# A change to a kernel

A Trainium2 kernel in raw Bass. Each change is traced through the code before it is run; then its result is given, and at the end why.

## The inputs

From the reference program:

~~~python
D_MODEL = 1024
BATCH = 1
SEQ = 256
DEPTH = 1
SSD_D_INNER = 1024
SSD_HEAD_DIM = 64
SSD_HEADS = SSD_D_INNER // SSD_HEAD_DIM
SSD_GROUPS = 2
SSD_STATE = 128
SSD_CONV = 4
SSD_CHUNK = 128
SSD_CONV_DIM = SSD_D_INNER + 2 * SSD_GROUPS * SSD_STATE
ATTN_HEAD_DIM = 128
ATTN_HEADS_PER_GROUP = 4
DILATED_GROUPS = ((128, 1), (512, 4), (2048, 16))
ATTN_HEADS = ATTN_HEADS_PER_GROUP * len(DILATED_GROUPS)
ATTN_WIDTH = ATTN_HEADS * ATTN_HEAD_DIM
ATTN_OUT_WIDTH = ATTN_HEADS_PER_GROUP * ATTN_HEAD_DIM
POOL_WINDOWS = (2, 4, 8, 16)
POOL_WIDTH = 1024
POOL_GROUP_WIDTH = POOL_WIDTH // len(POOL_WINDOWS)
N_BRANCHES = 3
D_FF = 4 * D_MODEL
EPS = 1e-6
IN_SIZES = (SSD_D_INNER, SSD_CONV_DIM, SSD_HEADS, ATTN_WIDTH, ATTN_WIDTH, ATTN_WIDTH, POOL_WIDTH, N_BRANCHES * D_MODEL)
IN_WIDTH = SSD_D_INNER + SSD_CONV_DIM + SSD_HEADS + 3 * ATTN_WIDTH + POOL_WIDTH + N_BRANCHES * D_MODEL
DEPTH_2 = 2
HEAD_DIM = 64
A_Q_HEADS = 8
A_KV_HEADS = 2
WINDOW = 128
N_BUCKETS = 32
def setup_inputs(seed=0):
    out = dict(first_inputs(seed))
    for name, value in second_inputs(seed + 1).items():
        if name != "x":
            out[name + "_2"] = value
    return out
def setup_inputs(seed=0):
    import zlib
    import numpy as np
    out = dict(_drawn_inputs(seed))
    spreads = {}
    factors = {'conv_b': 8.0,
     'd_skip': 6.009,
     'ssd_norm_w': 3.493,
     'q_norm_w': 7.292,
     'k_norm_w': 6.938,
     'pool_scale': 3.257,
     'rel_bias_2': 3.86,
     'norm_mix_w_2': 5.2,
     'norm_ffn_w_2': 6.277,
     'final_norm_w_2': 25.036,
     'attn_sinks_2': 48.611,
     'dn_norm_w_2': 8.0,
     'lru_conv_b_2': 39.894,
     'lru_gate_a_b_2': 200.0,
     'lru_gate_x_b_2': 64.0,
     'moe_router_b_2': 28.536}
    for name, (base, spread) in spreads.items():
        noise = np.random.default_rng([zlib.crc32(name.encode()), seed]).standard_normal(out[name].shape)
        drawn = base * np.exp(spread * noise) if base else spread * noise
        out[name] = jnp.asarray(drawn.astype(out[name].dtype))
    for name, factor in factors.items():
        out[name] = (out[name] * factor).astype(out[name].dtype)
    return out
~~~

## The kernel

This version passes the check below. Parts that the changes do not touch are left out, as marked.

~~~python
import math
from contextlib import ExitStack
import numpy as np
import concourse.bass as bass
from concourse import mybir
P = 128
F32 = mybir.dt.float32
F32R = mybir.dt.float32r
ACT = mybir.ActivationFunctionType
ALU = mybir.AluOpType
AX = mybir.AxisListType
D = 1024
S = 256
KT = D // P
TT = S // P
# ... lines 16 to 22 left out
F_EXPERT = 3584
EXPERTS = 8
ROUNDS = TT * EXPERTS
# ... lines 26 to 114 left out
        self.steps = 0
# ... lines 116 to 119 left out
        for pieces, kt, n, steps in chunks:
# ... lines 121 to 134 left out
def make_plan(w):
    plan = Plan()
# ... lines 137 to 142 left out
    def down(name, a, rows, steps=1):
# ... lines 144 to 176 left out
    gate, up = w["ffn_w_gate_2"][0], w["ffn_w_up_2"][0]
# ... lines 178 to 199 left out
class Lane:
    def __init__(self, eng, step):
        self.eng, self.step, self.count, self.last = eng, step, {}, None
    def __call__(self, ins, sem=None):
        sem = sem or self.step
        ins.then_inc(sem, 1)
        self.count[sem.name] = self.count.get(sem.name, 0) + 1
        self.last = (sem, self.count[sem.name])
    def settle(self):
        self.eng.wait_ge(*self.last)
# ... lines 210 to 212 left out
AS_, AP_, APT, AOT = 13312, 14848, 16384, 17920
PU, PP, PM = 4096, 6144, 8192
# ... lines 215 to 221 stand in the diff
DVB, DKBG, DKDEC = WRAW, WRAW + 1024, WRAW + 2048
DLQ, DDEC, DEGB = 10240, T5_OFF, WQ
# ... lines 224 to 230 left out
LH = LOUT
# ... lines 232 to 237 left out
OT_LOW, PM_LOW, YT_LOW, MIXT = (1152, 1408, 1664, 18944), 11776, SZ, SXX
# ... lines 239 to 243 left out
SLAB_PART = SLAB // 2
SUMS_AT = {2: 5, 4: 1}
def build(nc, w, consts_dram, const_at, out, scratch):
    with ExitStack() as ctx:
        def sb(name, *shape):
            return ctx.enter_context(nc.sbuf_tensor(name, [P, *shape], F32))
        sems = {}
        def sem(name):
            if name not in sems:
                sems[name] = ctx.enter_context(nc.semaphore(name))
            return sems[name]
# ... lines 255 to 258 left out
        gain = sb("gain", D)
# ... lines 260 to 264 left out
        small = sb("small", 640)
        rounds = ctx.enter_context(nc.sbuf_tensor("rounds", [P, 3 + 2 * TT], mybir.dt.int32))
        slot_of = sb("slot_of", TT, ROUNDS + 1)
        h_low = ctx.enter_context(nc.sbuf_tensor("h_low", [P, KT, S], F32R))
        with ExitStack() as early:
            part_high = early.enter_context(nc.sbuf_tensor("part_high", [P, HIGHS, PART], F32R))
            slab, ada, arena_t, ring, hT = (
                early.enter_context(nc.sbuf_tensor(name, [P, *shape], F32))
# ... lines 273 to 275 left out
        with ExitStack() as rounded:
            _, arena_split, ring_low, h_high = (
                rounded.enter_context(nc.sbuf_tensor(name, [P, *shape], F32R))
# ... lines 279 to 283 left out
        AR = alloc_views(arena_split)
        def split_sb(name, *shape):
            return ctx.enter_context(nc.sbuf_tensor(name, [P, *shape], F32R))
# ... lines 287 to 289 left out
        hidden_hl = split_sb("hidden_hl", 2, F_EXPERT // P, P)
        h_split = h_high, h_low
        assert 5 * HALF + 2 * (KT + F_EXPERT // P) * P <= HIGHS * PART + 2 * SLAB + XN
        ps = ctx.enter_context(nc.psum_tensor("ps", [P, 8, 512], F32))
        A = alloc_views(arena_t)
        slab_a = A(SLAB_AT, 3, 2 * D)
        slab_b = slab[:].rearrange("p a n -> p (a n)").rearrange("p (a n) -> p a n", n=D)
        TABLES = {"pool": ("pool_first0", "dist00", POOL_AT), "dist": ("dist00", "bucket_line", DIST_AT)}
        def con(name):
            o, n = const_at[name]
            return consts[:, o:o + n]
        def table(name):
            first, _, at = TABLES[name[:4]]
            o, n = const_at[name]
            return arena_t[:, at + o - const_at[first][0]:at + o - const_at[first][0] + n]
        def split_views(q):
            chunk, k0, k1 = plan.parts[q]
# ... lines 307 to 316 left out
        plan = make_plan(w)
# ... lines 318 to 323 left out
        ssd_ident16, ssd_causal16 = (arena_t[:, SMASK + 64 * i:SMASK + 64 * i + 64].bitcast(mybir.dt.bfloat16)
                                     for i in range(2))
# ... lines 326 to 335 stand in the diff
        def cd_tile(x_, k):
            return cd_tiles(x_, k, k + 1)
# ... lines 338 to 343 left out
        lin_done = sem("lin_done")
# ... lines 345 to 348 left out
        out_written = sem("out_written")
# ... lines 350 to 352 left out
        GU = F_EXPERT // 512
        E_CHUNKS = 3 * GU
        E_STEPS = 2 * E_CHUNKS
        def half_of(m):
            return landing(m), w_high[:, m % 3, :], w_low[:, m % 2, :]
# ... lines 358 to 360 left out
        def landing(m):
            p = half_at(m)
            if p == 2 * RING:
                return hT[:].rearrange("p k s -> p (k s)")
# ... lines 365 to 371 stand in the diff
        def _(sp):
            for t in range(TT):
                sp.dma_start(x[:, t, :], w["x"][0, t * P:(t + 1) * P, :]).then_inc(x_in, 16)
            sp.dma_start(consts[:, 0:n_early], consts_dram[:, 0:n_early]).then_inc(sem("consts_in"), 16)
            o, n = const_at["bucket_line"]
            sp.dma_start(A(BUCKET_AT, n)[0:33, :], consts_dram[0:33, o:o + n]).then_inc(sem("bias_in"), 16)
            sp.dma_start(A(REL_AT, 8)[0:32, :], w["rel_bias_2"]).then_inc(sem("bias_in"), 16)
# ... lines 379 to 385 left out
            for i, (pieces, kt, n, _) in enumerate(plan.chunks):
# ... lines 387 to 390 left out
                if i == 2 * RING + 1:
                    sp.dma_start(consts[:, n_early:n_const], consts_dram[:, n_early:n_const]).then_inc(rows_in, 16)
                    for name in SPREAD:
                        sp.dma_start(spr(name), w[name].broadcast_to([P, SPREAD[name][1]])).then_inc(rows_in, 16)
                    sp.dma_start(router[:], w["moe_router_w_2"][0].rearrange("(k p) e -> p k e", p=P)
                                 ).then_inc(rows_in, 16)
                if i == plan.stage["ffn"][0] + RING:
                    for at, name in ((LRU_A, "lru_gate_a_w_2"), (LRU_X, "lru_gate_x_w_2")):
                        sp.dma_start(A(at, KT, P), w[name][0].rearrange("n i j -> i n j")).then_inc(sem("tables_in"), 16)
                for name, stage in (("dist", "v"), ("pool", "pool_mix")):
                    if i == plan.stage[stage][0]:
                        first, end, at = TABLES[name]
                        a, b = const_at[first][0], const_at[end][0]
# ... lines 404 to 410 stand in the diff
                    sp.wait_ge(lin_done, lin0("ff2") + 8)
                    sp.dma_start(A(T5_OFF, 8, 256), skew).then_inc(sem("bias_in"), 16)
                for off, src in pieces:
                    m = src.shape[1] * src.shape[2]
                    dst = ring[:, i % RING, off:off + m].rearrange("p (k n) -> p k n", n=src.shape[2])
                    sp.dma_start(dst, src).then_inc(w_landed[i % RING], 16)
            down_rows = moe_down.rearrange("e f d -> (e f) d")
            def expert_half(e, m):
                if m < 4 * GU:
# ... lines 420 to 428 left out
                    sp.wait_ge(sem("low_ready"), e * E_STEPS + (before * E_STEPS + m - HALVES + 1))
# ... lines 430 to 434 left out
            sp.wait_ge(sem("routed"), 1)
            expert_half(0, 2 * RING)
            expert_weights(0, 0, HALVES)
            with sp.Fori(1, EXPERTS) as e:
                expert_weights(0, e)
            sp.wait_ge(sem("vector2"), 6)
            more = sp.value_load(rounds[0:1, 1:2], min_val=0, max_val=EXPERTS)
            with sp.If(more > 0):
                with sp.Fori(0, EXPERTS) as e:
# ... lines 444 to 452 stand in the diff
            uses[i % RING] += len(pieces)
# ... lines 454 to 459 left out
        def _(pool):
            first = ada_w[0].rearrange("(p k) n -> p k n", p=P)
# ... lines 462 to 497 left out
                    pool.wait_ge(sem("operand_ready"), OPERAND_READY["beta_decay"])
# ... lines 499 to 508 left out
            four = slice(0, 4)
            pool.wait_ge(sem("gathered_ready"), 1)
            nc.gpsimd.tensor_copy(tokens_hl[:, 0, four], A(EG, KT, P)[:, four]).then_inc(sem("tokens_high"), 1)
            pool.wait_ge(sem("tokens_high"), 1)
            nc.gpsimd.tensor_tensor(tokens_hl[:, 1, four], A(EG, KT, P)[:, four], tokens_hl[:, 0, four].bitcast(F32),
                                    ALU.subtract).then_inc(sem("tokens_low"), 1)
# ... lines 515 to 531 stand in the diff
                i = plan.stage[name][0] + c
                pieces, kt, n, _ = plan.chunks[i]
# ... lines 534 to 549 left out
            def parts_of(name, c):
                i = plan.stage[name][0] + c
                n = plan.chunks[i][2]
                for q in plan.parts_of[i]:
                    _, k0, k1 = plan.parts[q]
                    _, high, low = split_views(q)
# ... lines 556 to 581 left out
            def token_part(name, c, i, outs, terms=TERMS):
                chunk = plan.stage[name][0] + c
                q = plan.parts_of[chunk][i]
                _, k0, k1 = plan.parts[q]
# ... lines 586 to 715 left out
            pe.wait_ge(sem("operand_ready"), OPERAND_READY["line_lhs"])
# ... lines 717 to 857 left out
            pe.wait_ge(sem("operand_ready"), OPERAND_READY["dtA"])
            pe.matmul(ps[:, 5, 0:32], con("until"), small[:, 32:64], start=True, stop=True)
            pe.matmul(ps[:, 5, 32:48], con("after"), dtA[:, 0, :], start=True, stop=True).then_inc(sem("product_done"), 1)
# ... lines 861 to 885 left out
                pe.wait_ge(sem("operand_ready"), OPERAND_READY[f"y_normed{t}"])
# ... lines 887 to 889 left out
                mm.then_inc(sem("product_done"), 1)
# ... lines 891 to 899 left out
            mm.then_inc(sem("product_done"), 1)
# ... lines 901 to 908 left out
            mm.then_inc(sem("product_done"), 1)
            token_part("z", 0, 3, z0)
            pe.wait_ge(sem("operand_ready"), OPERAND_READY["xs_taken"])
            token_part("z", 1, 0, z1)
            pe.wait_ge(sem("operand_ready"), OPERAND_READY["ssd_inputs"])
# ... lines 914 to 917 left out
            mm.then_inc(sem("product_done"), 1)
# ... lines 919 to 925 left out
            mm.then_inc(sem("product_done"), 1)
# ... lines 927 to 936 left out
                        pe.wait_ge(sem("operand_ready"), OPERAND_READY["yoff_out"])
# ... lines 938 to 949 left out
                pe.wait_ge(sem("operand_ready"), OPERAND_READY[f"mix_done{t}"])
# ... lines 951 to 953 left out
                mm.then_inc(sem("product_done"), 1)
# ... lines 955 to 1057 left out
            pe.wait_ge(sem("operand_ready"), OPERAND_READY["dn_g"])
# ... lines 1059 to 1081 left out
                mm.then_inc(sem("product_done"), 1)
# ... lines 1083 to 1116 left out
            pe.wait_ge(sem("act_params"), 4)
# ... lines 1118 to 1122 left out
            pe.wait_ge(sem("operand_ready"), OPERAND_READY["kb"])
# ... lines 1124 to 1273 left out
                        pe.wait_ge(sem("vector2"), 1 + g // 2)
# ... lines 1275 to 1278 left out
                    mm.then_inc(sem("product_done"), 1)
            for c in range(7):
# ... lines 1281 to 1288 left out
                name, first = (("cd_xy", 0), ("cd_y", 3), ("cd_sc", 4))[(c >= 3) + (c >= 4)]
# ... lines 1290 to 1305 left out
            pe.wait_ge(sem("vector2"), 4)
# ... lines 1307 to 1336 left out
            gather(sem("gathered"))
            pe.wait_ge(sem("vector2"), 6)
# ... lines 1339 to 1344 stand in the diff
                    for h, bank in enumerate(banks):
                        for k in range(k_tiles):
                            for x_ in range(2):
                                pe.matmul(ps[:, bank, :], acts[:, x_, k0 + k, :], high[:, k, h * 512:(h + 1) * 512],
                                          start=(start and k + x_ == 0), stop=False)
                    pe.wait_ge(sem("low_ready"), i * E_STEPS + (m + 1))
                    for h, bank in enumerate(banks):
                        for k in range(k_tiles):
                            mm = pe.matmul(ps[:, bank, :], acts[:, 0, k0 + k, :], low[:, k, h * 512:(h + 1) * 512],
                                           start=False, stop=(stop and k == k_tiles - 1))
                    return mm
                for f in range(GU):
                    if f == 2:
                        pe.wait_ge(sem("expert_out"), i * 2 + 2)
                        pe.wait_ge(sem("selected"), i + 2)
                        number_tokens()
                    for kind in range(2):
                        if f >= 2:
                            pe.wait_ge(sem("moe_hidden") if kind else sem("moe_silu"), i * GU + (f - 1))
                        for half in range(2):
                            m = 4 * f + 2 * kind + half
                            if f + kind == 0:
                                pe.wait_ge(sem("tokens_low"), i * 2 + (half + 1))
                            split_product(m, 512, (2 * kind + f % 2,), tokens_hl, 4 * half, 4,
                                          half == 0, half == 1).then_inc(lin_done, 1)
                    if f:
                        turn_hidden(i, f - 1)
                pe.wait_ge(sem("slot_tokens"), i + 1)
# ... lines 1373 to 1385 stand in the diff
            eps = con("eps")
            def f(o, i, fn, s=None, **kw):
                L(nc.scalar.activation(o, i, fn, **kw), s)
            def copy(o, i, s=None):
                L(nc.scalar.copy(o, i), s)
            def rstd(dst, src, scale, s=None):
                f(dst, src, ACT.Ln, bias=eps, scale=scale)
# ... lines 1393 to 1396 left out
            def root_table():
                f(small[:, 630:631], eps, ACT.Sqrt)
            def half_squares(u, t, h):
                sl = slice(h * 512, (h + 1) * 512)
                ss, root = small[:, 626 + t:627 + t], small[:, 632 + t:633 + t]
# ... lines 1402 to 1406 left out
                    f(root, ss, ACT.Sqrt, sem("norm_root"), bias=root, scale=1.0 / D)
                L.settle()
            def turned_odd(u, t, tiles=range(1, KT, 2)):
                dst = A(H_OF[u], KT, S) if u in H_OF else hT
                act.wait_ge(sem("h_turned"), TT * u + t + 1)
                for k in tiles:
                    f(dst[:, k, t * P:(t + 1) * P], ps[:, 4 * t + k % 2, (k // 2) * P:(k // 2 + 1) * P], ACT.Identity,
                      sem("h_odd"), scale=shift[:, u % 2, k:k + 1],
                      bias=shift[:, u % 2, KT + k:KT + k + 1])
            def h_high(u, r):
                two = slice(2 * r, 2 * r + 2)
# ... lines 1418 to 1455 left out
            f(small[:, 608:624], spread[:, 96:112], ACT.Silu, sem("act_params"))
# ... lines 1457 to 1605 left out
            act.wait_ge(sem("product_done"), PRODUCT_DONE["acum_mm"])
# ... lines 1607 to 1630 left out
            act.wait_ge(sem("product_done"), PRODUCT_DONE["cb_mm"])
# ... lines 1632 to 1637 left out
            act.wait_ge(sem("product_done"), PRODUCT_DONE["state_mm"])
# ... lines 1639 to 1687 left out
                act.wait_ge(sem("product_done"), PRODUCT_DONE[f"y_turned{t}"])
# ... lines 1689 to 1700 left out
                act.wait_ge(sem("product_done"), PRODUCT_DONE[f"mix_turned{t}"])
# ... lines 1702 to 1807 left out
            act.wait_ge(sem("product_done"), PRODUCT_DONE["dn_gc"])
# ... lines 1809 to 1833 left out
            act.wait_ge(sem("product_done"), PRODUCT_DONE["dn_gcb"])
# ... lines 1835 to 1857 left out
            root_table()
            for ci in range(4):
# ... lines 1860 to 1862 left out
                    copy(o_[pb:pb + 64, t, :].rearrange("p (a b e) -> p a b e", b=2, e=64)[:, :, par, :],
                         ps[pb:pb + 64, par, 256:512].rearrange("p (a e) -> p a e", e=64), sem("dn_oc") if par else None)
# ... lines 1865 to 1872 stand in the diff
            def sw_high(c):
                for g in range(2 * c, min(2 * c + 2, 11)):
# ... lines 1875 to 1901 left out
            def lru_sigmoid(name, ns):
                for n in ns:
                    act.wait_ge(sem("product_done"), PRODUCT_DONE[f"{name}{n // 2}"])
                    f(A(LR if name == "lru_a" else LI, KT, S)[:, n, :],
                      ps[:, 4 + n // 2, (n % 2) * S:(n % 2 + 1) * S], ACT.Sigmoid, sem("lru_gate"),
                      bias=col("lru_gate_a_b_2" if name == "lru_a" else "lru_gate_x_b_2", n))
# ... lines 1908 to 1910 left out
            for c in range(7):
# ... lines 1912 to 1914 left out
                if c == 4:
                    L.settle()
                    for n in range(KT):
                        f(A(LA, KT, S)[:, n, :], A(LR, KT, S)[:, n, :], ACT.Exp, sem("scalar2") if n == KT - 1 else None,
                          scale=small[:, 408 + n:409 + n])
# ... lines 1920 to 1929 left out
                    act.wait_ge(sem("vector2"), 3)
# ... lines 1931 to 1938 left out
                for j in range(2):
# ... lines 1940 to 1942 left out
                    if g < 4:
# ... lines 1944 to 1947 left out
                        for n in (2 * g, 2 * g + 1):
                            f(A(LX, KT, S)[:, n, :], raw[:, n, 0:S], ACT.Identity, sem("cd_out1") if n % 2 else None,
                              scale=col("lru_conv_w_2", n), bias=col("lru_conv_b_2", n))
# ... lines 1951 to 1965 left out
            act.dma_start(token_rows.rearrange("(t p) n -> p t n", p=P), A(XN, TT, D)).then_inc(sem("rows_moved"), 16)
            act.wait_ge(sem("vector2"), 5)
# ... lines 1968 to 1972 left out
            def modulated(n, k):
                act.wait_ge(sem("gathered"), n)
                nc.scalar.activation(A(EG, KT, P)[:, k, :], ps[:, 0, k * P:(k + 1) * P], ACT.Identity,
                                     scale=shift[:, 1, k:k + 1], bias=shift[:, 1, KT + k:KT + k + 1])
            def store_output(block, copied):
                act.wait_ge(sem("expert_out"), copied)
                act.dma_start(expert_rows[bass.ds(block * P, P), :], A(EY, D)).then_inc(sem("rows_moved"), 16)
            act.wait_ge(sem("vector2"), 6)
            n_rounds = act.value_load(rounds[0:1, 0:1], min_val=EXPERTS, max_val=ROUNDS)
            act.wait_ge(sem("rows_moved"), 32)
            act.dma_start(A(FROW, D), w["final_norm_w_2"].rearrange("(a n) -> a n", a=1).broadcast_to([P, D])
                          ).then_inc(sem("rows_moved"), 16)
            with act.Fori(0, n_rounds) as i:
                for m in range(E_STEPS):
                    whole, high, _ = half_of(m)
# ... lines 1988 to 1991 left out
                    nc.scalar.copy(high, whole).then_inc(sem("high_ready"), 1)
                    if m == 3:
                        store_output(i, i * 2 + 2)
                    if m >= 4 and m % 4 == 0 and m <= 4 * GU:
                        c = m // 4 - 1
                        if c >= 2:
                            act.wait_ge(sem("moe_hidden"), i * GU + (c - 1))
                        nc.scalar.activation(A(ES, 2, 512)[:, c % 2, :], ps[:, c % 2, :], ACT.Silu
                                             ).then_inc(sem("moe_silu"), 1)
                    if m >= 10 and m % 4 == 2 and m < 10 + 4 * GU:
                        c = (m - 10) // 4
                        act.wait_ge(sem("hidden_turned"), i * GU + (c + 1))
                        nc.scalar.copy(hidden_hl[:, 0, 4 * c:4 * c + 4, :].rearrange("p a b -> p (a b)"), ps[:, 6 + c % 2, :]
                                       ).then_inc(sem("hidden_copied"), 1)
                    if 33 <= m < 37:
                        modulated(i + 3, m - 33)
# ... lines 2008 to 2021 stand in the diff
            V = nc.vector
            def tt(o, a, b, op, s=None):
                L(V.tensor_tensor(o, a, b, op), s)
            def ts(o, a, c1, op, c2=None, op2=None, s=None):
                if op2 is None:
                    L(V.tensor_scalar(o, a, c1, None, op), s)
                else:
                    L(V.tensor_scalar(o, a, c1, c2, op, op2), s)
            def stt(o, a, c, b, op, op2, s=None):
                L(V.scalar_tensor_tensor(out=o, in0=a, scalar=c, in1=b, op0=op, op1=op2), s)
            def copy(o, i, s=None):
                L(V.tensor_copy(o, i), s)
# ... lines 2034 to 2041 left out
            def first_add(g):
                h = g // 4
                dve.wait_ge(sem(f"slab_in{g % 3}"), 32 * (g // 3 + 1))
                half = ada[:, 0:2 * D].rearrange("p (a n) -> p a n", n=D)[:, :, h * 512:(h + 1) * 512]
# ... lines 2046 to 2070 left out
                dve.wait_ge(sem("act_params"), 1)
# ... lines 2072 to 2076 left out
                   A(REL_AT, 8)[0:33, :].unsqueeze(2).broadcast_to([33, 8, P]), ALU.mult, sem("operand_ready"))
# ... lines 2078 to 2129 left out
                dve.wait_ge(sem("norm_root"), TT * u + t + 1)
# ... lines 2131 to 2206 left out
                        tt(mix[:, t, :], mix[:, t, :], tmp[:, t, :], ALU.add, sem("operand_ready") if i == 2 else None)
# ... lines 2208 to 2281 left out
            dve.wait_ge(sem("act_params"), 3)
# ... lines 2283 to 2353 left out
               small[:, 0:16].unsqueeze(1).broadcast_to([P, 2, 16]), ALU.mult, sem("operand_ready"))
# ... lines 2355 to 2387 left out
            dve.wait_ge(sem("product_done"), PRODUCT_DONE["xs_turned"])
# ... lines 2389 to 2396 left out
            L(V.memset(small[:, 638:639], 0.0), sem("operand_ready"))
# ... lines 2398 to 2401 left out
            L(V.memset(small[:, 638:639], 0.0), sem("operand_ready"))
# ... lines 2403 to 2424 left out
            dve.wait_ge(sem("product_done"), PRODUCT_DONE["yoff_mm"])
            for g in range(2):
                tt(heads(A(SXD, D)[:, g * 512:(g + 1) * 512], 8), heads(ps[:, g, :], 8),
                   per_head(small[:, 272 + 8 * g:280 + 8 * g], 8), ALU.mult, sem("operand_ready") if g else None)
# ... lines 2429 to 2455 left out
                       s=sem("operand_ready") if g else None)
# ... lines 2457 to 2532 left out
               small[:, 16:24].unsqueeze(1).broadcast_to([P, 2, 8]), ALU.mult, sem("operand_ready"))
# ... lines 2534 to 2612 left out
            tt(small[:, SBG:SBG + 16], beta, eg, ALU.mult, sem("operand_ready"))
            dve.wait_ge(sem("product_done"), PRODUCT_DONE["dn_beta"])
            dve.wait_ge(sem("l2_normed"), 2)
            tt(A(DKB, 1024), A(DQKV + 1024, 1024), ps[:, 4:6, :].rearrange("p a b -> p (a b)"), ALU.mult,
               sem("operand_ready"))
# ... lines 2618 to 2662 left out
            o_ = A(DO, TT, 512)
            by_head = lambda a: a.rearrange("p (h e) -> p h e", e=64)
# ... lines 2665 to 2672 stand in the diff
                tt(by_head(o_[:, t, :]), by_head(o_[:, t, :]), r.unsqueeze(2).broadcast_to([P, 8, 64]), ALU.mult)
                L.settle()
# ... lines 2675 to 2763 left out
                    ts(Rf, Rf, -1.0, ALU.mult, 0.0, ALU.max, s=sem("vector2"))
# ... lines 2765 to 2792 left out
                        L(V.memset(small[:, 638:639], 0.0), sem("vector2"))
# ... lines 2794 to 2823 left out
            top, best = [small[:, 568 + 2 * i:570 + 2 * i] for i in range(2)], small[:, 572:574]
# ... lines 2825 to 2841 left out
            tt(mask, pick[0], pick[1], ALU.add, sem("vector2"))
            tt(small[:, 502:504], top[1], top[0], ALU.subtract, sem("vector2"))
# ... lines 2844 to 2871 left out
            stt(over, rank, -1.0 * P, over, ALU.mult, ALU.add)
            L.settle()
            for j in range(2):
                tt(pick[j], pick[j], over, ALU.mult)
                L.settle()
# ... lines 2877 to 2884 stand in the diff
            def modulate(n, tiles):
                dve.wait_ge(sem("gathered"), n)
# ... lines 2887 to 2890 left out
            def gathered_low(n, four):
# ... lines 2892 to 2906 stand in the diff
            dve.wait_ge(sem("tokens_high"), 2)
            V.tensor_tensor(tokens_hl[:, 1, 4:8], gathered[:, 4:8], tokens_hl[:, 0, 4:8].bitcast(F32), ALU.subtract
                            ).then_inc(sem("tokens_low"), 1)
            with dve.Fori(0, n_rounds) as i:
                def hidden_product(f):
                    dve.wait_ge(sem("moe_silu"), i * GU + (f + 1))
                    dve.wait_ge(lin_done, i * E_STEPS + (plan.steps + 4 * f + 4))
                    if f >= 2:
                        dve.wait_ge(sem("hidden_turned"), i * GU + (f - 1))
                    V.tensor_tensor(A(EH, 2, 512)[:, f % 2, :], A(ES, 2, 512)[:, f % 2, :], ps[:, 2 + f % 2, :],
                                    ALU.mult).then_inc(sem("moe_hidden"), 1)
                for m in range(E_STEPS):
                    whole, high, low = half_of(m)
                    if m == 2 + 4 * GU:
                        hidden_product(GU - 1)
                    dve.wait_ge(sem("high_ready"), i * E_STEPS + (m + 1))
# ... lines 2923 to 2929 stand in the diff
                        dve.wait_ge(sem("routed"), i + 4)
                        V.tensor_copy(rounds[:, 2 + 2 * TT:3 + 2 * TT], ps[:, 4, 0:1]).then_inc(sem("slot_tokens"), 1)
                    if m >= 6 and m % 4 == 2 and m < 2 + 4 * GU:
                        hidden_product((m - 6) // 4)
                    if m >= 10 and m % 4 == 2 and m < 10 + 4 * GU:
                        f = (m - 10) // 4
                        dve.wait_ge(sem("hidden_copied"), i * GU + (f + 1))
                        high, low = (hidden_hl[:, j, 4 * f:4 * f + 4, :].rearrange("p a b -> p (a b)") for j in range(2))
                        V.tensor_tensor(low, ps[:, 6 + f % 2, :], high.bitcast(F32), ALU.subtract)
                    if 33 <= m < 37:
                        ins = modulate(i + 3, (m - 29,))
                        if m == 36:
# ... lines 2942 to 2968 stand in the diff
    "w_out", "w_ff1", "w_ff2", "c_2", "rel_bias_2", "ada_w_2", "ada_b_2", "norm_mix_w_2", "norm_ffn_w_2",
# ... lines 2970 to 2974 left out
def program(nc, shapes):
    w = {n: nc.dram_tensor(f"in_{n}", shapes[n], F32, kind="ExternalInput").ap() for n in _INS}
# ... lines 2977 to 2990 left out
~~~

## The check

Each version is built for the chip and then run in the instruction-level simulator with its race detector on. The run must end, and the outputs must be finite and agree with the reference within bounds. A version can fail by a data race, a semaphore race, a deadlock, NaN or inf, wrong values, a read of memory that it has not written, or a refusal by the build. The simulator fills memory that was never written with NaN and refuses most reads of bytes that still belong to an earlier tile. The race detector takes semaphore waits and drains, with what follows from them, as order. Queue order serves between TensorE's matmuls and transposes, except in the row-tile case below; on another engine it does not order a compute instruction's write after an earlier compute instruction's read, whatever the distance. It also counts as data races, when nothing orders them, two engines on one PSUM bank and 32-partition quadrant, reads included; two matmuls from different row tiles of one tiling mode into one bank and quadrant; and two Pool instructions in which different Q7 cores both read or both write the same 16 partitions, the cores being counted from each operand's start partition. A wait on an engine's compute instruction covers its earlier compute instructions. Most reads of SBUF or PSUM bytes last written under another tensor's name are refused, padding included.

## Change 1, to the kernel above

~~~diff
--- before.py
+++ after.py
@@ -215,7 +215,9 @@
 SRAW, SX, SZ, SXC, SXX, SXD, SB, SST, SCB = 4096, 7296, 10368, 12416, 14464, 16512, 17536, 17792, 18816
 SE, SMASK = 6144, 19416
 FH, FT, FP = 2048, 13312, 15360
-XN, EG, EH, ES, ESEL, EY, MO, FROW, ECHOICE = 10240, 12288, 13312, 14336, 15360, 16128, 17152, 18176, 10240
+XN, EG, EH, ES, ESEL, ELAST, EROW, EY, MO, FROW = 10240, 12288, 13312, 14336, 15360, 15616, 15872, 16128, 17152, 18176
+EROWS = (9216, 11264)
+GATE1, GATE2, GATE_LAST, LAST_AT, LAST_TMP = 400, 402, 404, 406, 408
 DOUT, DQKV, DKB, DGS, WRAW = 0, 2048, 5120, 6144, 7168
 WS, WPT, T5_OFF, WQ, WK, WV = 10276, 12324, 14372, 16420, 17444, 17956
 WRS = WS
@@ -326,10 +328,11 @@
         ident16, causal16 = (arena_t[:, DMASK + 64 * i:DMASK + 64 * i + 64].bitcast(mybir.dt.bfloat16) for i in range(2))
         OPERAND_READY = {name: i + 1 for i, name in enumerate((
             "line_lhs", "dtA", "xs_taken", "ssd_inputs", "yoff_out", "y_normed0", "y_normed1", "mix_done0", "mix_done1",
-            "dn_g", "beta_decay", "kb"))}
+            "dn_g", "beta_decay", "kb", "dn_oss0", "dn_oss1"))}
         PRODUCT_DONE = {name: i + 1 for i, name in enumerate((
             "acum_mm", "xs_turned", "cb_mm", "state_mm", "yoff_mm", "y_turned0", "y_turned1",
-            "mix_turned0", "mix_turned1", "dn_gc", "dn_beta", "dn_gcb", *(f"lru_{x_}{g}" for x_ in "ax" for g in range(4))))}
+            "mix_turned0", "mix_turned1", "dn_gc", "dn_beta", "dn_gcb", *(f"lru_{x_}{g}" for x_ in "ax" for g in range(4)),
+            *(f"last_{t}{h}" for t in range(TT) for h in range(2))))}
         def cd_tiles(x_, k0, k1):
             off = ((LR if k0 < KT else LOUT) + k0 * S) if x_ == 0 else (LX + k0 * S if k0 < KT else LOW_SC + (k0 - KT) * S)
             return AR(off, (k1 - k0) * S)
@@ -365,7 +368,8 @@
             return ring[:, p // 2, (p % 2) * HALF:(p % 2 + 1) * HALF]
         assert E_STEPS % HALVES == 0 and HALF == KT * S
         ROUND_USES = E_STEPS // HALVES
-        expert_rows = nc.dram_tensor("expert_rows", ((ROUNDS + 1) * P, D), F32, kind="Internal").ap()
+        expert_rows = nc.dram_tensor("expert_rows", (ROUNDS * P, D), F32, kind="Internal").ap()
+        last_slots = nc.dram_tensor("last_slots", (TT * P,), F32, kind="Internal").ap()
         token_rows = nc.dram_tensor("token_rows", (TT * P, D), F32, kind="Internal").ap()
         moe_gate, moe_up, moe_down = w["moe_w_gate_2"][0], w["moe_w_up_2"][0], w["moe_w_down_2"][0]
         @block.sync
@@ -404,7 +408,7 @@
                         sp.wait_ge(sem("line_out"), 16)
                         sp.dma_start(A(at, b - a), consts_dram[:, a:b]).then_inc(sem("tables_in"), 16)
                 if i == plan.stage["gate_b"][0]:
-                    sp.dma_start(expert_rows[(EXPERTS + 1) * P:, :], moe_down[0, 0:EXPERTS * P, :]
+                    sp.dma_start(expert_rows[EXPERTS * P:, :], moe_down[0, 0:EXPERTS * P, :]
                                  ).then_inc(sem("rows_moved"), 16)
                 if i == plan.stage["qkv_b"][0]:
                     skew = bass.AP(tensor=scratch.tensor, offset=127, ap=[[8 * 384 - 1, P], [384, 8], [1, 256]])
@@ -444,9 +448,11 @@
                     expert_weights(EXPERTS, e)
             sp.end_ifs()
             for t in range(TT):
-                sp.wait_ge(sem("x_final"), TT + t + 1)
-                sp.dma_start(out[0, t * P:(t + 1) * P, :], A(ECHOICE + 2 * t * D, D)).then_inc(out_written, 16)
-            sp.wait_ge(out_written, 16 * TT)
+                for h in range(2):
+                    sl = slice(h * 512, (h + 1) * 512)
+                    sp.wait_ge(sem("x_final"), 2 * TT + 2 * t + h + 1)
+                    sp.dma_start(out[0, t * P:(t + 1) * P, sl], A(EROWS[t], D)[:, sl]).then_inc(out_written, 16)
+            sp.wait_ge(out_written, 16 * 2 * TT)
         landed_at = []
         uses = [0] * RING
         for i, (pieces, *_) in enumerate(plan.chunks):
@@ -515,17 +521,68 @@
             pool.wait_ge(sem("vector2"), 6)
             n_rounds = pool.value_load(rounds[0:1, 0:1], min_val=EXPERTS, max_val=ROUNDS)
             slot_token = rounds[:, 2 + 2 * TT:3 + 2 * TT].bitcast(mybir.dt.uint32)
-            pool.wait_ge(sem("slot_tokens"), 1)
-            with pool.Fori(0, n_rounds) as i:
+            L = Lane(pool, sem("pool_step"))
+            G = nc.gpsimd
+            def two(c):
+                return small[:, c:c + 2]
+            top = two(568), two(570)
+            gate = two(GATE1), two(GATE2)
+            limit, back, in_last = small[:, LAST_TMP:LAST_TMP + 1], (two(LAST_TMP + 2), two(LAST_TMP + 4)), \
+                (two(LAST_TMP + 6), two(LAST_TMP + 8))
+            L(G.tensor_scalar(limit, small[:, 572:573], 1.0 * P, -1.0, ALU.mult, ALU.add))
+            L.settle()
+            for j in range(2):
+                L(G.tensor_scalar(back[j], top[j], limit, None, ALU.subtract))
+                L(G.tensor_scalar(top[j], top[j], limit, None, ALU.min))
+            L.settle()
+            for j in range(2):
+                L(G.tensor_copy(rounds[:, 2 + TT * j:2 + TT * j + TT], top[j]))
+                L(G.tensor_scalar(in_last[j], back[j], 0.5, None, ALU.is_ge))
+            L.settle()
+            for j in range(2):
+                L(G.tensor_tensor(back[j], back[j], in_last[j], ALU.mult))
+            L.settle()
+            L(G.tensor_tensor(two(LAST_AT), back[0], back[1], ALU.add))
+            L.settle()
+            L(G.tensor_scalar(two(LAST_AT), two(LAST_AT), -1.0, None, ALU.add))
+            L.settle()
+            pool.dma_start(last_slots.rearrange("(p t) -> p t", t=TT), two(LAST_AT)).then_inc(sem("pool_moved"), 16)
+            pool.wait_ge(sem("vector2"), 7)
+            for j in range(2):
+                L(G.tensor_tensor(in_last[j], in_last[j], gate[j], ALU.mult))
+            L.settle()
+            for j in range(2):
+                L(G.tensor_tensor(gate[j], gate[j], in_last[j], ALU.subtract))
+            L(G.tensor_tensor(two(GATE_LAST), in_last[0], in_last[1], ALU.add))
+            pool.wait_ge(sem("pool_moved"), 16)
+            pool.dma_start(A(EROW, TT * P), last_slots.rearrange("(a n) -> a n", a=1).broadcast_to([P, TT * P])
+                           ).then_inc(sem("pool_moved"), 16)
+            pool.wait_ge(sem("pool_moved"), 32)
+            by_tile = A(EROW, P, TT).rearrange("p n t -> p t n")
+            L(G.tensor_scalar(A(ELAST, TT, P), by_tile, con("token_number")[:, 0:1], None, ALU.is_equal),
+              sem("last_block"))
+            L.settle()
+            def fetch():
                 pool.indirect_dma_start(A(XN, D), None, token_rows, bass.IndirectOffsetOnAxis(ap=slot_token, axis=0)
                                         ).then_inc(sem("tokens_fetched"), 16)
-                pool.wait_ge(sem("slot_tokens"), i + 2)
-            pool.wait_ge(sem("scalar2"), 6)
-            for t in range(TT):
-                for j in range(2):
+            pool.wait_ge(sem("slot_tokens"), 1)
+            with pool.Fori(1, n_rounds) as i:
+                fetch()
+                pool.wait_ge(sem("rows_moved"), i * 16 + 64)
+                pool.wait_ge(sem("slot_tokens"), i + 1)
+            fetch()
+            for j in range(2):
+                for t in range(TT):
                     row = rounds[:, 2 + TT * j + t:3 + TT * j + t].bitcast(mybir.dt.uint32)
-                    pool.indirect_dma_start(A(ECHOICE + (2 * t + j) * D, D), None, expert_rows,
-                                            bass.IndirectOffsetOnAxis(ap=row, axis=0)).then_inc(sem(f"chosen{t}"), 16)
+                    pool.indirect_dma_start(A(EROWS[t], D), None, expert_rows, bass.IndirectOffsetOnAxis(ap=row, axis=0)
+                                            ).then_inc(sem("pool_moved"), 16)
+                pool.wait_ge(sem("pool_moved"), 32 + 16 * TT * (j + 1))
+                for t in range(TT):
+                    L(G.tensor_scalar(A(EROWS[t], D), A(EROWS[t], D), gate[j][:, t:t + 1], None, ALU.mult))
+                L.settle()
+                for t in range(TT):
+                    L(G.tensor_tensor(x[:, t, :], x[:, t, :], A(EROWS[t], D), ALU.add), sem("last_block"))
+                L.settle()
         @block.tensor
         def _(pe):
             def weights(name, c):
@@ -1339,6 +1396,19 @@
             pe.wait_ge(sem("gain_out"), 5)
             n_rounds = pe.value_load(rounds[0:1, 0:1], min_val=EXPERTS, max_val=ROUNDS)
             with pe.Fori(0, n_rounds) as i:
+                def last_product(m, acts, k0):
+                    high, low = (a.rearrange("p (k n) -> p k n", n=D) for a in half_of(m)[1:])
+                    pe.wait_ge(sem("high_ready"), i * E_STEPS + (m + 1))
+                    for h in range(2):
+                        sl = slice(h * 512, (h + 1) * 512)
+                        for k in range(2):
+                            for x_ in range(2):
+                                pe.matmul(ps[:, 4 + h, :], acts[:, x_, k0 + k, :], high[:, k, sl], start=False, stop=False)
+                        if h == 0:
+                            pe.wait_ge(sem("low_ready"), i * E_STEPS + (m + 1))
+                        for k in range(2):
+                            mm = pe.matmul(ps[:, 4 + h, :], acts[:, 0, k0 + k, :], low[:, k, sl], start=False, stop=(k == 1))
+                        mm.then_inc(sem("half_summed") if h == 0 else lin_done, 1)
                 def split_product(m, n, banks, acts, k0, k_tiles, start, stop):
                     high, low = (a.rearrange("p (k n) -> p k n", n=n) for a in half_of(m)[1:])
                     pe.wait_ge(sem("high_ready"), i * E_STEPS + (m + 1))
@@ -1373,13 +1443,23 @@
                 for f in range(GU):
                     for half in range(2):
                         m = 4 * GU + 2 * f + half
-                        split_product(m, D, (4, 5), hidden_hl, 4 * f + 2 * half, 2,
-                                      f + half == 0, f == GU - 1 and half == 1).then_inc(lin_done, 1)
+                        if m == E_STEPS - 1:
+                            last_product(m, hidden_hl, 4 * f + 2 * half)
+                        else:
+                            split_product(m, D, (4, 5), hidden_hl, 4 * f + 2 * half, 2, f + half == 0, False
+                                          ).then_inc(lin_done, 1)
                     if f == 0:
                         turn_hidden(i, GU - 1)
                     if f == 1:
                         pe.wait_ge(sem("tokens_fetched"), i * 16 + 16)
                         turn_fetched()
+            pe.wait_ge(sem("last_block"), 1)
+            pe.wait_ge(sem("tokens_low"), n_rounds * 2 + 2)
+            for t in range(TT):
+                for h in range(2):
+                    pe.wait_ge(sem("expert_out"), n_rounds * 2 + (h + 1))
+                    pe.matmul(ps[:, 2 * t + h, :], A(ELAST, TT, P)[:, t, :], A(EY, D)[:, h * 512:(h + 1) * 512],
+                              start=True, stop=True).then_inc(sem("product_done"), 1)
         @block.scalar
         def _(act):
             L = Lane(act, sem("act_step"))
@@ -1865,8 +1945,8 @@
                 if ci % 2:
                     L.settle()
                     f(A(DSQ + 512 * t, 512), o_[:, t, :], ACT.Square, sem("dn_osq"))
-                    act.wait_ge(sem("dn_oss"), t + 1)
-                    f(small[:, 448 + 8 * t:456 + 8 * t], small[:, 432 + 8 * t:440 + 8 * t], ACT.Sqrt, sem("dn_oroot"),
+                    act.wait_ge(sem("operand_ready"), OPERAND_READY[f"dn_oss{t}"])
+                    f(small[:, 448 + 8 * t:456 + 8 * t], small[:, 432 + 8 * t:440 + 8 * t], ACT.Sqrt, sem("act_params"),
                       bias=eps, scale=1.0 / 64)
             feed(ffn)
             norm_stage(3)
@@ -2008,14 +2088,18 @@
                     if m == 37:
                         act.wait_ge(sem("high_ready"), i * E_STEPS + (m + 1))
                         gathered_high(i + 3)
-            store_output(n_rounds, n_rounds * 2 + 2)
-            act.wait_ge(sem("rows_moved"), n_rounds * 16 + 64)
-            f(small[:, 630:631], eps, ACT.Sqrt, sem("scalar2"))
+            root_table()
             for t in range(TT):
-                act.wait_ge(sem("x_final"), t + 1)
-                f(A(FROW - D, D), x[:, t, :], ACT.Square, accum_out=small[:, 626 + t:627 + t])
-                L.settle()
-                f(small[:, 632 + t:633 + t], small[:, 626 + t:627 + t], ACT.Sqrt, sem("norm_root"), bias=eps, scale=1.0 / D)
+                for h in range(2):
+                    act.wait_ge(sem("x_final"), 2 * t + h + 1)
+                    ss, root = small[:, 626 + t:627 + t], small[:, 632 + t:633 + t]
+                    f(A(FROW - D + 512 * h, 512), x[:, t, h * 512:(h + 1) * 512], ACT.Square, accum_out=ss)
+                    L.settle()
+                    if h == 0:
+                        f(root, ss, ACT.Identity, bias=eps, scale=1.0 / D)
+                    else:
+                        f(root, ss, ACT.Sqrt, sem("norm_root"), bias=root, scale=1.0 / D)
+                    L.settle()
         @block.vector
         def _(dve):
             L = Lane(dve, sem("dve_step"))
@@ -2665,8 +2749,8 @@
             def gate_out(t):
                 dve.wait_ge(sem("dn_osq"), t + 1)
                 L(V.tensor_reduce(small[:, 432 + 8 * t:440 + 8 * t], by_head(A(DSQ + 512 * t, 512)), AX.X, ALU.add),
-                  sem("dn_oss"))
-                dve.wait_ge(sem("dn_oroot"), t + 1)
+                  sem("operand_ready"))
+                dve.wait_ge(sem("act_params"), 4 + t + 1)
                 r = small[:, 448 + 8 * t:456 + 8 * t]
                 L(V.reciprocal(r, r))
                 L.settle()
@@ -2877,8 +2961,6 @@
                 L(V.tensor_reduce(top[j], pick[j], AX.X, ALU.add))
                 L.settle()
                 ts(top[j], top[j], (EXPERTS + 1.0) * P - 1.0, ALU.add)
-                L.settle()
-                copy(rounds[:, 2 + TT * j:2 + TT * j + TT], top[j])
             L.settle()
             L(V.memset(small[:, 638:639], 0.0), sem("vector2"))
             gathered = A(EG, KT, P)
@@ -2892,15 +2974,20 @@
                 dve.wait_ge(sem("tokens_high"), n)
                 V.tensor_tensor(tokens_hl[:, 1, four], A(EG, KT, P)[:, four], tokens_hl[:, 0, four].bitcast(F32),
                                 ALU.subtract).then_inc(sem("tokens_low"), 1)
-            def copy_output(n_done, moved):
-                dve.wait_ge(lin_done, n_done)
-                dve.wait_ge(sem("rows_moved"), moved)
-                for h in range(2):
-                    sl = slice(h * 512, (h + 1) * 512)
-                    V.tensor_tensor(A(EY, D)[:, sl], ps[:, 4 + h, :], gain[:, sl], ALU.mult).then_inc(sem("expert_out"), 1)
+            def copy_half(h):
+                sl = slice(h * 512, (h + 1) * 512)
+                V.tensor_tensor(A(EY, D)[:, sl], ps[:, 4 + h, :], gain[:, sl], ALU.mult).then_inc(sem("expert_out"), 1)
             n_rounds = dve.value_load(rounds[0:1, 0:1], min_val=EXPERTS, max_val=ROUNDS)
             for h in range(2):
                 modulate(h + 1, range(4 * h, 4 * h + 4)).then_inc(sem("gathered_ready"), 1)
+            first, second = small[:, GATE1:GATE1 + 2], small[:, GATE2:GATE2 + 2]
+            e = small[:, 500:502]
+            dve.wait_ge(sem("scalar2"), 5)
+            ts(first, e, 1.0, ALU.add)
+            L.settle()
+            L(V.reciprocal(first, first))
+            L.settle()
+            tt(second, e, first, ALU.mult, sem("vector2"))
             dve.wait_ge(sem("gathered_ready"), 2)
             dve.wait_ge(sem("tokens_low"), 1)
             V.tensor_copy(tokens_hl[:, 0, 4:8], gathered[:, 4:8]).then_inc(sem("tokens_high"), 1)
@@ -2923,7 +3010,10 @@
                     dve.wait_ge(lin_done, i * E_STEPS + (plan.steps + m - 1))
                     V.tensor_tensor(low, whole, high.bitcast(F32), ALU.subtract).then_inc(sem("low_ready"), 1)
                     if m == 2:
-                        copy_output(i * E_STEPS + plan.steps, i * 16 + 48)
+                        dve.wait_ge(lin_done, i * E_STEPS + plan.steps)
+                        dve.wait_ge(sem("rows_moved"), i * 16 + 48)
+                        for h in range(2):
+                            copy_half(h)
                     if m == 3:
                         build_selection(i + 1).then_inc(sem("selected"), 1)
                     if m == 12:
@@ -2942,27 +3032,26 @@
                             ins.then_inc(sem("gathered_ready"), 1)
                     if m in (38, 39):
                         gathered_low(i + 3, slice(4 * (m - 38), 4 * (m - 37)))
-            copy_output(n_rounds * E_STEPS + plan.steps, n_rounds * 16 + 48)
-            first, second = small[:, 574:576], small[:, 500:502]
-            V.memset(small[:, 637:638], 0.0).then_inc(sem("slot_tokens"), 1)
-            ts(first, second, 1.0, ALU.add)
-            L.settle()
-            L(V.reciprocal(first, first))
-            L.settle()
-            tt(second, second, first, ALU.mult)
-            L.settle()
+            dve.wait_ge(sem("rows_moved"), n_rounds * 16 + 48)
+            dve.wait_ge(sem("half_summed"), n_rounds)
+            copy_half(0)
+            dve.wait_ge(lin_done, n_rounds * E_STEPS + plan.steps)
+            copy_half(1)
+            dve.wait_ge(sem("last_block"), 1 + 2 * TT)
             for t in range(TT):
-                dve.wait_ge(sem(f"chosen{t}"), 32)
-                for j, weight in enumerate((first, second)):
-                    stt(x[:, t, :], A(ECHOICE + (2 * t + j) * D, D), weight[:, t:t + 1], x[:, t, :], ALU.mult, ALU.add,
-                        sem("x_final") if j else None)
-                    L.settle()
+                for h in range(2):
+                    sl = slice(h * 512, (h + 1) * 512)
+                    dve.wait_ge(sem("product_done"), PRODUCT_DONE[f"last_{t}{h}"])
+                    stt(x[:, t, sl], ps[:, 2 * t + h, :], small[:, GATE_LAST + t:GATE_LAST + t + 1], x[:, t, sl],
+                        ALU.mult, ALU.add, sem("x_final"))
             for t in range(TT):
                 dve.wait_ge(sem("norm_root"), 12 + t + 1)
                 L(V.reciprocal(small[:, 602 + t:603 + t], small[:, 632 + t:633 + t]))
                 L.settle()
-                stt(A(ECHOICE + 2 * t * D, D), x[:, t, :], small[:, 602 + t:603 + t], A(FROW, D), ALU.mult, ALU.mult,
-                    sem("x_final"))
+                for h in range(2):
+                    sl = slice(h * 512, (h + 1) * 512)
+                    stt(A(EROWS[t], D)[:, sl], x[:, t, sl], small[:, 602 + t:603 + t], A(FROW, D)[:, sl],
+                        ALU.mult, ALU.mult, sem("x_final"))
 _INS = [
     "x", "c", "w_ada", "b_ada", "norm1_w", "norm2_w", "w_in", "conv_w", "conv_b", "dt_bias", "a_log", "d_skip",
     "ssd_norm_w", "w_ssd_out", "q_norm_w", "k_norm_w", "w_attn_out", "w_pool_mix", "pool_scale", "w_pool_out",
~~~

### Trace

1. Inventory, in diff order.
   - Arena: ELAST 15616, EROW 15872, EROWS (9216, 11264). `small` columns from 400: GATE1, GATE2, GATE_LAST, LAST_AT, LAST_TMP.
   - Names: two more `operand_ready` entries and four more `product_done` entries.
   - DRAM: `expert_rows` loses a block, `last_slots` is added, and the initial fill starts at row 1024.
   - SP: output goes in four halves on `x_final`.
   - Pool: slot arithmetic on `top`, gate arithmetic, a one-hot ELAST, a reshaped fetch loop, and scaling and adding of chosen rows into `x`.
   - PE: `last_product` on banks 4 and 5, then four matmuls into banks 0 to 3.
   - ACT: `dn_oroot` becomes `act_params`; the last store is dropped; squares go in halves.
   - DVE: `dn_oss` becomes `operand_ready`; the copy into `rounds` goes; gates come early; the tail is new.

2. Arena and DRAM sizes. ELAST is TT*P = 256 columns, 15616 to 15872. EROW is 256, up to 16128 = EY. The fetch writes XN 10240 to 11264, and EROWS[1] is 11264 to 12288 = EG, so these do not overlap. EROWS[0] is 9216 to 10240, below XN. The assert bounds the split tensors by the sum that ends at XN, but HIGHS, PART and SLAB are left out, so whether `hidden_hl` reaches column 9216 cannot be decided. `expert_rows` has 16*128 = 2048 rows; the fill covers 1024 to 2047 from 1024 source rows, which matches.

3. Fetch loop. Does the shifted loop hang? Round r raises `slot_tokens` to r+1 at its m == 12. Pool waits for 1, then at i = 1 fetches for round 0 and waits `rows_moved` 16+64 = 80. The fill, the token rows and FROW give 48; each round's store adds 16, so 80 means the stores of rounds 0 and 1. Round 1 makes that store at m = 3, before its `slot_tokens` 2. PE in round 0 needs only 16 on `tokens_fetched`, already issued. With n_rounds = 8 the last trip, i = 7, waits 176 = 48 + 8*16, all eight stores. The extra `fetch()` makes eight fetches. No cycle, and the gathers from `expert_rows` follow every store.

4. Rows and values. The store in round i puts the previous output in block i, so block n_rounds is the one left in EY. If column 572 holds the round count (its writer is left out), `limit` = n_rounds*128 - 1. A slot in the last block gives `back` from 1 to 128; others give at most 0 and are masked. The sum less 1 is a row 0 to 127, or -1. The clipped index stays within the 2048 rows. The DRAM order (p t) is read back as `"p (n t)"` through `A(EROW, P, TT)`, consistently. The contents of `token_number` are left out.

5. Pool slot arithmetic, instruction by instruction. `limit` is written and settled. Then, with no settle inside the loop:
   `L(G.tensor_scalar(back[j], top[j], limit, None, ALU.subtract))`
   `L(G.tensor_scalar(top[j], top[j], limit, None, ALU.min))`
   For j = 0 the first instruction reads `small[:, 568:570]` into 410:412 and the second writes 568:570. For j = 1 it is 570:572. What orders the write after the first one's read? `Lane.__call__` only increments `pool_step`; only `settle` waits. The settle stands after the loop. `limit` is computed before, so neither instruction depends on the other through a wait. Both are on Pool, and the check states that queue order outside TensorE does not order a write after an earlier read. The Trainium skill's GPSIMD page likewise says that completion does not hold back the next Pool instruction, although one core serves its own partitions in sequence. This pair is unordered by the detector's rule: a write-after-read on `top[0]`, and again on `top[1]`.

6. Is there some other wait that orders it? The instructions are adjacent, with no DMA, wait or drain between them. DVE's last write to `top` is ordered by `vector2` 6, which covers the input only. The suspicion stands.

7. The remaining Pool instructions. The copies to `rounds` and the `is_ge` follow a settle. `back *= in_last` reads `in_last`; the later write to `in_last` follows settles. `gate -= in_last` and the GATE_LAST sum only share reads of `in_last`. EROWS[t] is scaled after `pool_moved` 64, settled, added, settled, and then overwritten by the j = 1 gather, which waits to 96. These hold. Pool touches no PSUM.

8. Gates on DVE. `first` is written, settled, inverted, settled; `tt(second, e, first, ...)` raises `vector2` to 7. The waits at 4, 5 and 6 fit mask, difference and memset, so the new increment is the seventh. Pool waits for 7 before changing the gates. DVE at that point waits only on ACT's `scalar2` 5 (its increment is in left-out lines), with no return dependence on Pool's later work.

9. PE tail. `last_product` closes bank 4 and increments `half_summed` on its last matmul, once per round, n_rounds in all. DVE reads bank 4 while PE writes bank 5, which are different banks. `high_ready` and `low_ready` are waited before use. `expert_out` reaches 2*n_rounds in the loop, then +1 and +2, as PE waits. Banks 0 to 3: `tokens_low` at n_rounds*2+2 comes after DVE's last `hidden_product` and after ACT's modulated reads through `tokens_high`. ELAST is covered by `last_block` 1.

10. Final tail. `last_block` reaches 1 + 4 = 5, DVE's threshold. `x_final` goes 1 to 4 for sums and 5 to 8 for outputs, matching ACT's 2t+h+1 and SP's 4+2t+h+1. ACT settles after each read of `ss` before the next accumulator write, which is the very pattern step 5 lacks. `norm_root` still gains one per tile. `act_params` 5 and 6 follow the earlier 4, and the two `dn_oss` entries are last in `operand_ready`.

11. Weighing. The counts checked close, with no deadlock and no wrong value found in printed lines. EROWS[0] remains open because its neighbours' sizes are unprinted. The unsettled pair on `top[j]` is certain on every schedule under the stated rule and is met before the expert rounds begin. The forecast is a data race on `small[:, 568:570]` between the Pool subtract's read and the Pool min's write.

Verdict before the run: it fails with a data race (chance of passing: 17 in 100).

### Result

The version passed the check. It also gave the right result on a Trainium2 chip.

## Why change 1 passed

A near version was refused by the build:

~~~text
ValueError: I-1297: Engine Pool is invalid for TensorScalarPtr instruction. Must be DVE. A scalar_tensor_tensor runs only on the Vector engine (DVE), and the compiler refuses the program. Use nc.vector.scalar_tensor_tensor
  line 3070, in kernel: arrays["in_consts"] = program(nc, {n: inputs[n].shape for n in _INS})
  line 3063, in program: build(nc, w, consts_dram, at, out, scratch)
  line 464, in build: @block.gpsimd
  line 576, in _: L(G.scalar_tensor_tensor(out=x[:, t, :], in0=A(EROWS[t], D), scalar=gate[j][:, t:t + 1], in1=x[:, t, :],
~~~

From that version to this one (the hunks that bear on the fault; 7 others are left out):

~~~diff
--- before.py
+++ after.py
@@ -554,26 +555,32 @@
                 L(G.tensor_tensor(gate[j], gate[j], in_last[j], ALU.subtract))
             L(G.tensor_tensor(two(GATE_LAST), in_last[0], in_last[1], ALU.add))
-            pool.wait_ge(sem("last_slots"), 16)
+            pool.wait_ge(sem("pool_moved"), 16)
             pool.dma_start(A(EROW, TT * P), last_slots.rearrange("(a n) -> a n", a=1).broadcast_to([P, TT * P])
-                           ).then_inc(sem("last_slots"), 16)
-            pool.wait_ge(sem("last_slots"), 32)
+                           ).then_inc(sem("pool_moved"), 16)
+            pool.wait_ge(sem("pool_moved"), 32)
             by_tile = A(EROW, P, TT).rearrange("p n t -> p t n")
             L(G.tensor_scalar(A(ELAST, TT, P), by_tile, con("token_number")[:, 0:1], None, ALU.is_equal),
-              sem("last_ready"))
+              sem("last_block"))
             L.settle()
-            with pool.Fori(0, n_rounds) as i:
-                pool.wait_ge(sem("slot_tokens"), i + 1)
+            def fetch():
                 pool.indirect_dma_start(A(XN, D), None, token_rows, bass.IndirectOffsetOnAxis(ap=slot_token, axis=0)
                                         ).then_inc(sem("tokens_fetched"), 16)
-            pool.wait_ge(sem("rows_moved"), n_rounds * 16 + 48)
+            pool.wait_ge(sem("slot_tokens"), 1)
+            with pool.Fori(1, n_rounds) as i:
+                fetch()
+                pool.wait_ge(sem("rows_moved"), i * 16 + 64)
+                pool.wait_ge(sem("slot_tokens"), i + 1)
+            fetch()
             for j in range(2):
                 for t in range(TT):
                     row = rounds[:, 2 + TT * j + t:3 + TT * j + t].bitcast(mybir.dt.uint32)
                     pool.indirect_dma_start(A(EROWS[t], D), None, expert_rows, bass.IndirectOffsetOnAxis(ap=row, axis=0)
-                                            ).then_inc(sem(f"chosen{t}"), 16)
+                                            ).then_inc(sem("pool_moved"), 16)
+                pool.wait_ge(sem("pool_moved"), 32 + 16 * TT * (j + 1))
                 for t in range(TT):
-                    pool.wait_ge(sem(f"chosen{t}"), 16 * (j + 1))
-                    L(G.scalar_tensor_tensor(out=x[:, t, :], in0=A(EROWS[t], D), scalar=gate[j][:, t:t + 1], in1=x[:, t, :],
-                                             op0=ALU.mult, op1=ALU.add), sem("x_gathered"))
+                    L(G.tensor_scalar(A(EROWS[t], D), A(EROWS[t], D), gate[j][:, t:t + 1], None, ALU.mult))
+                L.settle()
+                for t in range(TT):
+                    L(G.tensor_tensor(x[:, t, :], x[:, t, :], A(EROWS[t], D), ALU.add), sem("last_block"))
                 L.settle()
         @block.tensor
@@ -3031,9 +3038,9 @@
             dve.wait_ge(lin_done, n_rounds * E_STEPS + plan.steps)
             copy_half(1)
-            dve.wait_ge(sem("x_gathered"), 2 * TT)
+            dve.wait_ge(sem("last_block"), 1 + 2 * TT)
             for t in range(TT):
                 for h in range(2):
                     sl = slice(h * 512, (h + 1) * 512)
-                    dve.wait_ge(sem("last_rows"), 2 * t + h + 1)
+                    dve.wait_ge(sem("product_done"), PRODUCT_DONE[f"last_{t}{h}"])
                     stt(x[:, t, sl], ps[:, 2 * t + h, :], small[:, GATE_LAST + t:GATE_LAST + t + 1], x[:, t, sl],
                         ALU.mult, ALU.add, sem("x_final"))
~~~

The place most likely to break was adding the chosen rows to `x` on Pool. The near version used `G.scalar_tensor_tensor`, and the build refused it: "Engine Pool is invalid for TensorScalarPtr instruction. Must be DVE". That rule comes from the message. This version splits the work into `G.tensor_scalar(A(EROWS[t], D), ..., gate[j][:, t:t + 1], None, ALU.mult)`, then `L.settle()`, then `G.tensor_tensor(x[:, t, :], x[:, t, :], A(EROWS[t], D), ALU.add)`. All operands are in SBUF, and the build accepted both forms.

The order also holds. `pool_moved` reaches 32+32 = 64 before the first scaling and 96 before the second. The settle covers the scaled rows before they are added, and the settle after the adds covers them before the next gather overwrites them. Pool raises `last_block` by 1 for ELAST and by 4 for the adds, and DVE waits for `1 + 2 * TT` = 5 before touching `x`. The gathers follow the last store: at 8 rounds the last trip waits 7*16+64 = 176 = 48+8*16.

The near version's run stopped at the build, so it shows nothing about its ordering. The simulator pass and the chip result were both reported for this version.

The trace in hindsight. Step 5 went wrong, with steps 6 and 11 resting on it. It took the `ALU.subtract` reading `top[j]` and the `ALU.min` writing it as a certain race. The GPSIMD page it cited says a core starts the next instruction "as soon as it finishes its share" of the last. The operands are all-partition column slices of `small`, so each core meets only its own partitions, and its read precedes its write. That closes the pair for the chip.

The check's text, that queue order does not order a write after an earlier read except on TensorE, reads the other way; the detector reported nothing. Why it accepted the pair is not shown. "Certain on every schedule" was not earned.

Step 7 closed the Pool block with "These hold" and never asked whether each new opcode is legal on Pool, the one place where the near version failed. The recounted numbers in steps 3, 4, 9 and 10 stand.

To carry over. When work moves to Pool, check each opcode's legality there first, since a fused `scalar_tensor_tensor` is refused.
